# A change to a kernel

A Trainium2 kernel in raw Bass. Each change is traced through the code before it is run; then its result is given, and at the end why.

## The inputs

From the reference program:

~~~python
D_MODEL = 1024
BATCH = 1
SEQ = 256
DEPTH = 2
N_MIXERS = 2
N_GLA_LAYERS = (DEPTH + 1) // 2
N_ATTN_LAYERS = DEPTH // 2
GRID_W = 64
GLA_HEADS = 4
GLA_KEY_DIM = D_MODEL // 2
GLA_VAL_DIM = D_MODEL
GLA_DK = GLA_KEY_DIM // GLA_HEADS
GLA_DV = GLA_VAL_DIM // GLA_HEADS
GLA_GATE_RANK = 16
GLA_GATE_NORMALIZER = 16.0
GLA_CHUNK = 64
GLA_IN_DIM = 2 * GLA_KEY_DIM + 2 * GLA_VAL_DIM + 2 * GLA_GATE_RANK
ATTN_HEAD_DIM = 128
ATTN_Q_HEADS = D_MODEL // ATTN_HEAD_DIM
ATTN_KV_HEADS = 2
ATTN_GROUP = ATTN_Q_HEADS // ATTN_KV_HEADS
ATTN_QKV_DIM = (ATTN_Q_HEADS + 2 * ATTN_KV_HEADS) * ATTN_HEAD_DIM
QUERY_BLOCK = 128
ROPE_THETA = 10000.0
ROPE_PAIRS_PER_AXIS = ATTN_HEAD_DIM // 4
D_FF = 2816
CONV_WIDTH = 3
NORM_EPS = 1e-6
DEPTH_2 = 1
D_CONV = 1024
CONV_WIDTH_2 = 31
RWKV_HEAD = 64
RWKV_HEADS = D_MODEL // RWKV_HEAD
D_RWKV = RWKV_HEADS * RWKV_HEAD
DECAY_LORA = 64
AAA_LORA = 64
TS_WIDTH = 3 * D_RWKV + DECAY_LORA + AAA_LORA
RMS_EPS = 1e-6
LN_EPS = 1e-5
def setup_inputs(seed=0):
    out = dict(first_inputs(seed))
    for name, value in second_inputs(seed + 1).items():
        if name != "x":
            out[name + "_2"] = value
    return out
def setup_inputs(seed=0):
    import zlib
    import numpy as np
    out = dict(_drawn_inputs(seed))
    spreads = {}
    factors = {'norm_mix': 4.296,
     'norm_ffn': 5.729,
     'gla_b_gate_f': 2.891,
     'gla_b_gate_b': 2.954,
     'gla_norm': 8.0,
     'attn_q_norm': 23.378,
     'attn_k_norm': 28.658,
     'ffn_b_conv': 5.969,
     'ada_b_2': 8.0,
     'norm_g_2': 3.24,
     'conv_b_2': 64.0,
     'conv_ln_g_2': 64.0,
     'conv_ln_b_2': 64.0,
     'rwkv_w2_2': 64.0,
     'rwkv_a0_2': 8.0,
     'rwkv_a2_2': 3.282,
     'rwkv_k_k_2': 64.0,
     'rwkv_k_a_2': 8.0,
     'rwkv_gn_g_2': 52.12,
     'rwkv_gn_b_2': 64.0}
    for name, (base, spread) in spreads.items():
        noise = np.random.default_rng([zlib.crc32(name.encode()), seed]).standard_normal(out[name].shape)
        drawn = base * np.exp(spread * noise) if base else spread * noise
        out[name] = __import__('jax').numpy.asarray(drawn.astype(out[name].dtype))
    for name, factor in factors.items():
        out[name] = (out[name] * factor).astype(out[name].dtype)
    return out
~~~

## The kernel

This version passes the check below. Parts that the changes do not touch are left out, as marked.

~~~python
from contextlib import ExitStack
import numpy as np
import concourse.bass as bass
from concourse import mybir
F32 = mybir.dt.float32
F32R = mybir.dt.float32r
I32 = mybir.dt.int32
ALU = mybir.AluOpType
ACT = mybir.ActivationFunctionType
AX_X = mybir.AxisListType.X
P = 128
D = 1024
T = 256
KT = D // P
# ... lines 15 to 20 left out
RING = 3
BW = 256
# ... lines 23 to 27 left out
N_GIN = 0
# ... lines 29 to 31 left out
N_AOUT = N_QKV + 6
# ... lines 33 to 52 left out
NAME_AT = {_n: _item for _item, _n in PLACE.items()}
# ... lines 54 to 72 left out
NV = _at
# ... lines 74 to 81 left out
NCST = _at
def constants():
# ... lines 84 to 100 left out
    for lev in range(6):
        a, b = np.arange(P)[:, None], np.arange(64)[None, :]
        h, a = 1 << lev, a % 64
        lo, hi = (a, b) if lev == 0 else (b, a)
# ... lines 105 to 111 left out
class Chain:
    def __init__(self, eng, sem):
        self.eng, self.sem, self.n, self.turn = eng, sem, 0, None
    def done(self, ins):
        ins.then_inc(self.sem, 1)
        self.n += 1
# ... lines 118 to 120 left out
    def all(self, back=0):
        self.eng.wait_ge(self.sem, self.value(back))
    def step(self, ins):
        self.done(ins)
        self.all()
# ... lines 126 to 131 left out
def program(nc, a, out):
    with ExitStack() as ctx:
# ... lines 134 to 136 left out
        def sem(name):
            if name not in sems:
                sems[name] = ctx.enter_context(nc.semaphore(name))
            return sems[name]
        X = sb("x", [P, KT, T])
        HF = sb("hf", [P, KT, T])
        xh_at = nc.sbuf_base + -nc.sbuf_base % 32
        XP = sb("x_parts", [P, 2, KT, T], F32R)
        XH, XL = XP[:, 0, :, :], XP[:, 1, :, :]
# ... lines 146 to 149 left out
        GH, GL = GP[:, 0, :, :], GP[:, 1, :, :]
        RAW = sb("raw", [P, RING, KT, BW])
        WP = sb("w_parts", [P, 2, RING, KT, BW], F32R)
        WH, WL = WP[:, 0, :, :, :], WP[:, 1, :, :, :]
# ... lines 154 to 156 left out
        CYL, CYH = (CYP[:, part, 0:KT * T].rearrange("p (k t) -> p k t", k=KT) for part in range(2))
        CYP = CYP[:, :, 0:KT * T].rearrange("p a (k t) -> p a k t", k=KT)
        YH = nc.alloc_sbuf_tensor_at("rwkv_y_hi", [P, KT, T], F32R, offset=big_at + 8 * T * 4)[:]
# ... lines 160 to 167 left out
        WLH = nc.alloc_sbuf_tensor_at("w_lora_hi", [P, KT, P], F32R, offset=big_at + 57 * T * 4)[:]
        WLL = nc.alloc_sbuf_tensor_at("w_lora_lo", [P, KT, P], F32R, offset=big_at + 24 * T * 4)[:]
        V = sb("vecs", [P, NV])
        C = sb("consts", [P, NCST])
        U = sb("u", [P, 2, 2, T + 2])
        RS = sb("rs", [P, T])
        small = sb("small", [P, 64])
        mod = sb("mod", [P, 32])
        LNR = sb("ln_rstd_tile", [P, T])
# ... lines 177 to 179 left out
        eps_rms, eps_ln, eps_gn, half_ln = (C[:, NCST - 4 + j:NCST - 3 + j] for j in range(4))
        UPS = [ctx.enter_context(nc.psum_tensor(f"banks{2 * i}{2 * i + 1}", [P, 2, 512], F32))[:] for i in range(2)]
        PS = [UPS[i // 2][:, i % 2, :] for i in range(4)]
# ... lines 183 to 187 left out
        def vec(name, j=0, n=1):
            return V[:, COL[name] + j:COL[name] + j + n]
        ident, ones, blk = cst("ident"), cst("ones"), cst("blk")
        def big(j, n=KT):
            return BIG[:, j, 0:n, :]
        BT = BIG[:, :, :, :].rearrange("p j k t -> p (j k) t")
# ... lines 194 to 197 left out
        raw_landed = [sem(f"raw_landed{i}") for i in range(RING)]
        w_hi_ready, w_lo_ready, block_done = sem("w_hi_ready"), sem("w_lo_ready"), sem("block_done")
# ... lines 200 to 205 stand in the diff
            act.wait_ge(raw_landed[n % RING], 16 * (n // RING + 1) + 16 * i)
            if n >= RING:
                act.wait_ge(block_done, n - RING + 1 + RING * i)
            nc.scalar.activation(WH[:, n % RING, :, :], RAW[:, n % RING, :, :], ACT.Copy)\
                .then_inc(w_hi_ready, 1)
        def split_lo(eng, n, i=0):
            eng.wait_ge(w_hi_ready, n + 1 + RING * i)
            eng.tensor_tensor(WL[:, n % RING, :, :], RAW[:, n % RING, :, :],
                              WH[:, n % RING, :, :].bitcast(F32), ALU.subtract).then_inc(w_lo_ready, 1)
        def load(sp, n, src, i=0):
            if n >= RING:
                sp.wait_ge(w_lo_ready, n - RING + 1 + RING * i)
# ... lines 218 to 220 left out
            sp.dma_start(dst, src).then_inc(raw_landed[n % RING], 16)
        def split_hi_half(act, n, half):
            if half == 0:
                act.wait_ge(raw_landed[n % RING], 16 * (n // RING + 1))
                act.wait_ge(block_done, n - RING + 1)
            ks = slice(4 * half, 4 * half + 4)
            ins = nc.scalar.activation(WH[:, n % RING, ks, :], RAW[:, n % RING, ks, :], ACT.Copy)
            if half:
                ins.then_inc(w_hi_ready, 1)
        def split_lo_half(dve, n, half):
            if half == 0:
                dve.wait_ge(w_hi_ready, n + 1)
            ks = slice(4 * half, 4 * half + 4)
            ins = nc.vector.tensor_tensor(WL[:, n % RING, ks, :], RAW[:, n % RING, ks, :],
                                          WH[:, n % RING, ks, :].bitcast(F32), ALU.subtract)
            if half:
                ins.then_inc(w_lo_ready, 1)
        def cols(w, c0):
            return w[:, c0:c0 + BW].rearrange("(k p) n -> p k n", p=P)
# ... lines 240 to 247 left out
        def product(pe, n, bank, xh, xl, i=0, moving_weights=False, ready=None, between_halves=None):
# ... lines 249 to 264 left out
            last.then_inc(block_done, 1)
        def halved(pe, n, bank, i=0, ready=None):
            pe.wait_ge(w_lo_ready, n + 1 + RING * i)
# ... lines 268 to 277 left out
            last.then_inc(block_done, 1)
# ... lines 279 to 285 left out
        w_r = sb("w_r", [P, KT, 32])
        w_up = BT[:, 48:52, :].rearrange("p (d a) t -> p d (a t)", d=2)
        w_lora = BT[:, 24:28, :].rearrange("p a (b c) -> p (a b) c", c=128)
# ... lines 289 to 291 left out
        @block.sync
# ... lines 293 to 307 stand in the diff
                .then_inc(sem("late_consts_landed"), 16)
            columns(a["gla_w_in"], N_GIN + 9, 9 * BW, 3)
            columns(a["gla_w_out"], N_GOUT, 0, 4)
# ... lines 311 to 327 left out
            sp.wait_ge(sem("attn_split"), QH)
            sp.dma_start(w_lora, w_in[:, 6 * D:6 * D + P].rearrange("(k p) n -> p k n", p=P))\
                .then_inc(sem("lora_landed"), 16)
            sp.dma_start(w2a2[0:64, :], a["rwkv_w2_2"]).then_inc(sem("lora_landed"), 16)
            sp.dma_start(w2a2[64:128, :], a["rwkv_a2_2"]).then_inc(sem("lora_landed"), 16)
# ... lines 333 to 336 left out
            for n in range(N_L3, N_END):
# ... lines 338 to 340 left out
                if (name, j) == ("val", 0):
                    sp.wait_ge(sem("normed"), 20)
# ... lines 343 to 361 left out
        ATT = sb("att", [P, 2, P])
# ... lines 363 to 401 left out
        LORA, Z = RS, ATT[:, :, :].rearrange("p a t -> p (a t)")
# ... lines 403 to 407 left out
        S8 = tiles(55, 8)
        CONV = HF
        GT = sb("gate_tiles", [P, 2, 2, T])
        TAPS = 31 * KT
        CSUM = U[:, 0, :, 0:T]
# ... lines 413 to 419 left out
                .then_inc(sem("rank_landed"), 16)
# ... lines 421 to 424 left out
                    pool.dma_start(w_up[rows, d, :], a[name]).then_inc(sem("rank_landed"), 16)
# ... lines 426 to 440 left out
        def put_blocks(s, names, last=24):
# ... lines 442 to 461 left out
        for k, q in enumerate((0, 1, 3, 5, 6, 7, 9)):
# ... lines 463 to 466 left out
            put_at(q // 24 - 1, q % 24, ("taps", TAPS * k // TAP_SLOTS, TAPS * (k + 1) // TAP_SLOTS))
# ... lines 468 to 479 stand in the diff
                s = n % RING
                for m in range(2):
                    for k in range(KT):
                        if m == 0 and k % 2 == 0:
                            pe.wait_ge(sem("early_split"), 4 * i + k // 2 + 1)
                        last = three(PS[bank][:, m * T:(m + 1) * T], WH[:, s, k, m * P:(m + 1) * P],
                                     WL[:, s, k, m * P:(m + 1) * P], eh[:, k, :], el[:, k, :], k == 0, k == KT - 1)
                        if m == 0 and k % 2:
                            pe.wait_ge(sem("squares_ready"), 4 * i + k // 2 + 1)
# ... lines 489 to 491 left out
                            if k == KT - 1:
                                summed.then_inc(sem("square_sums"), 1)
                last.then_inc(block_done, 1)
# ... lines 495 to 499 left out
            def mlp(layer, n0, e0):
                g0 = layer * (FI + 1)
                def ready(k):
# ... lines 503 to 509 left out
                def down(n, s, i=0, first=False, last=False):
                    pe.wait_ge(w_lo_ready, n + 1 + RING * i)
                    wh = WH[:, n % RING, :, :].rearrange("p (k c) n -> p k (c n)", k=2)
                    wl = WL[:, n % RING, :, :].rearrange("p (k c) n -> p k (c n)", k=2)
                    for k, m in [(k, m) for ms in ((range(4), range(4, 8)) if last else (range(8),))
# ... lines 515 to 522 left out
                            nc.tensor.matmul(ps, wh[:, k, ms], GH[:, gk, :], start=start, stop=False,
                                             skip_group_check=True)
                            nc.tensor.matmul(ps, wh[:, k, ms], GL[:, gk, :], start=False, stop=False,
                                             skip_group_check=True)
                            ins = nc.tensor.matmul(ps, wl[:, k, ms], GH[:, gk, :], start=False, stop=stop,
                                                   skip_group_check=True)
                            if stop and m in (1, 3, 5):
                                ins.then_inc(sem("down_summed"), 1)
                    ins.then_inc(block_done, 1)
# ... lines 532 to 541 left out
            def start_product(n):
                eh, el = EARLY[0]
                pe.wait_ge(w_lo_ready, n + 1)
                for m in range(2):
                    ms = slice(m * P, (m + 1) * P)
                    for k in range(KT):
# ... lines 548 to 561 stand in the diff
                                         skip_group_check=True)
# ... lines 563 to 582 stand in the diff
                    last = nc.tensor.matmul(PS[4 + 2 * d + h // 2][:, (h % 2) * T:(h % 2 + 1) * T],
                                            w_up[:, d, h * P:(h + 1) * P], RANK, start=True, stop=True)
                last.then_inc(sem("gate_logits"), 1)
            start_product(N_GIN + 1)
            for j in range(2, 8):
                if j >= RING:
                    pe.wait_ge(evacuated, E_GIN + j - RING + 1)
                product(pe, N_GIN + j, bank_of(N_GIN + j), XH, XL, moving_weights=j >= 4,
                        ready=normed_tile if j == 2 else None)
# ... lines 592 to 642 left out
            def gla_gate(j, m):
                n = N_GIN + 8 + j
                if m == 0:
                    pe.wait_ge(w_lo_ready, n + 1)
# ... lines 647 to 651 left out
                if m:
                    last.then_inc(block_done, 1)
# ... lines 654 to 661 left out
            def gla_out_part(j, first, last):
                n = N_GOUT + j
                if first == 0:
                    pe.wait_ge(w_lo_ready, n + 1)
                for k in range(first, last):
                    if k % 2 == 0:
                        pe.wait_ge(sem("gla_out_split"), k // 2 + 1)
                    for m in range(2):
                        ms = slice(m * P, (m + 1) * P)
                        ps, wh, wl = PS[bank_of(n)][:, m * T:(m + 1) * T], WH[:, n % RING, k, ms], WL[:, n % RING, k, ms]
                        nc.tensor.matmul(ps, wh, GH[:, k, :], start=k == 0 and m == 0, stop=False, skip_group_check=True)
                        nc.tensor.matmul(ps, wh, GL[:, k, :], start=False, stop=False, skip_group_check=True)
                        done = nc.tensor.matmul(ps, wl, GH[:, k, :], start=False, stop=k == KT - 1,
# ... lines 675 to 681 stand in the diff
            for h in range(GH_):
                gla_gate(h, 0)
# ... lines 684 to 742 left out
            def out_part(j, pair):
                n = N_AOUT + j
                if pair == 0 and j < RING:
# ... lines 746 to 752 stand in the diff
                pe.wait_ge(sem("attn_split"), 2 * pair + 2)
                for k in (2 * pair, 2 * pair + 1):
                    for m in range(2):
                        ps = PS[bank_of(n)][:, m * T:(m + 1) * T]
                        wh, wl = (w[:, n % RING, k, m * P:(m + 1) * P] for w in (WH, WL))
                        nc.tensor.matmul(ps, wh, GH[:, k, :], start=k == 0 and m == 0, stop=False,
                                         skip_group_check=True)
                        nc.tensor.matmul(ps, wh, GL[:, k, :], start=False, stop=False, skip_group_check=True)
                        last = nc.tensor.matmul(ps, wl, GH[:, k, :], start=False, stop=k == KT - 1,
                                                skip_group_check=True)
                if pair == 3:
                    last.then_inc(block_done, 1)
            def half_of(j, m):
                n = N_QKV + j
                if m == 0:
                    pe.wait_ge(w_lo_ready, n + 1)
# ... lines 769 to 782 left out
                if m:
                    last.then_inc(block_done, 1)
# ... lines 785 to 849 left out
                            pe.wait_ge(sem("early_split"), 16 + k // 2 + 1)
# ... lines 851 to 853 left out
                            pe.wait_ge(sem("squares_ready"), 16 + k // 2 + 1)
# ... lines 855 to 858 left out
                                sums_done.then_inc(sem("square_sums"), 1)
# ... lines 860 to 881 left out
            def operands(n, m, k):
                s, ms = n % RING, slice(m * P, (m + 1) * P)
                hi, lo = {"cout": (CYH, CYL), "rout": (YH, XL), "out": (GH, GL)}.get(NAME_AT[n][0], (XH, XL))
                return (PS[bank_of(n)][:, m * T:(m + 1) * T], WH[:, s, k, ms], WL[:, s, k, ms], hi[:, k, :],
                        lo[:, k, :])
            def unit(n, u):
                if u == 0:
                    pe.wait_ge(w_lo_ready, n + 1)
# ... lines 890 to 895 left out
                if u == 7:
                    last.then_inc(block_done, 1)
            def rout_part(j, k):
                n = N_ROUT + j
                if k == 0:
                    pe.wait_ge(w_lo_ready, n + 1)
                    bank_freed(n)
                pe.wait_ge(sem("rwkv_split"), k + 1)
                for m in range(2):
                    ps, wh, wl, xh, xl = operands(n, m, k)
                    nc.tensor.matmul(ps, wh, xh, start=k == 0 and m == 0, stop=False, skip_group_check=True)
                    nc.tensor.matmul(ps, wh, xl, start=False, stop=False, skip_group_check=True)
                    last = nc.tensor.matmul(ps, wl, xh, start=False, stop=k == KT - 1, skip_group_check=True)
                if k == KT - 1:
                    last.then_inc(block_done, 1)
            def whole(n):
                for u in range(8):
# ... lines 913 to 925 stand in the diff
            def slot(s, r):
# ... lines 927 to 932 left out
                        ln(item[1])
# ... lines 934 to 940 stand in the diff
                    pe.wait_ge(sem("gn_rstd"), p - 3)
                if p >= 2:
                    pe.wait_ge(sem("y_ready"), 5 * (p - 1))
                nc.tensor.matmul(PS[2][:, 0:T], w2a2[0:64, p * P:(p + 1) * P], LORA[0:64, :],
                                 start=True, stop=True)
                nc.tensor.matmul(PS[6][:, 0:T], w2a2[64:128, p * P:(p + 1) * P], LORA[64:128, :],
# ... lines 947 to 956 left out
            def gn(p, r):
# ... lines 958 to 964 stand in the diff
                sc = SC[p % 2]
# ... lines 966 to 977 left out
                elif r == 1:
# ... lines 979 to 991 left out
                    for rows, other in ACROSS:
                        nc.tensor.matmul(PS[4][other, 0:T], ident[rows, rows], XT0[rows, :], start=True, stop=False,
                                         skip_group_check=True)
# ... lines 995 to 1031 left out
            def chain(p, r):
# ... lines 1033 to 1035 left out
                if hop == 0:
# ... lines 1037 to 1052 left out
                    if c:
                        for rows in HEADS:
                            nc.tensor.matmul(PS[7][rows, oc], ST[rows, :], kr[rows, 1, c, :], start=False, stop=False,
                                             skip_group_check=True)
# ... lines 1057 to 1064 left out
                else:
# ... lines 1066 to 1070 left out
                    if c < NC - 1:
                        for x in range(2):
                            for rows in HEADS:
                                last = nc.tensor.matmul(PS[3][rows, 128:192], TK[p % 2][rows, c, x, :],
                                                        uv[x][rows, c, :], start=x == 0, stop=x == 1,
                                                        skip_group_check=True)
# ... lines 1077 to 1129 left out
                    pe.wait_ge(sem("squares_ready"), 20 + k + 1)
                    last = nc.tensor.matmul(PS[3][:, 0:T], ones, HF[:, k, :], start=k == 0, stop=k == KT - 1)
                last.then_inc(sem("square_sums"), 1)
# ... lines 1133 to 1142 left out
        def _(act):
# ... lines 1144 to 1148 left out
            def rsqrt(dst, sums, scale, eps, name):
                ch.step(nc.scalar.activation(dst, sums, ACT.Ln, scale=scale, bias=eps))
                nc.scalar.activation(dst, dst, ACT.Exp, scale=-0.5).then_inc(sem(name), 1)
# ... lines 1152 to 1156 left out
                        .then_inc(sem("squares_ready"), 1)
# ... lines 1158 to 1169 left out
                        .then_inc(sem("squares_ready"), 1)
            def norm_split(i, last=False, then=None, modulate=False):
                logs_and_exps()
                act.wait_ge(sem("square_sums"), i + 1)
# ... lines 1174 to 1200 left out
            def mlp(layer, n0):
# ... lines 1202 to 1215 left out
                def turn(i, down_split):
# ... lines 1217 to 1220 left out
                    act.wait_ge(block_done, n0 + 2 + RING * i)
# ... lines 1222 to 1228 left out
                for m, (convolved, count) in enumerate((("gate_half", layer + 1), ("gate_convolved", g0 + FI))):
# ... lines 1230 to 1232 left out
                    nc.scalar.activation(GH[:, 2 + m, :], HID[:, m, :], ACT.Copy).then_inc(sem("hidden_hi"), 1)
                split_hi(act, n0 + 3 * FI + 1)
            logs_and_exps()
            for g in range(4):
                act.wait_ge(sem(f"x_landed{g}"), 16 if g else 32)
                nc.scalar.activation(HF[:, 2 * g:2 * g + 2, :], X[:, 2 * g:2 * g + 2, :], ACT.Square)\
                    .then_inc(sem("squares_ready"), 1)
                for k in (2 * g, 2 * g + 1):
# ... lines 1241 to 1251 stand in the diff
            def normed_hi(g):
                act.wait_ge(sem("normed"), g + 1)
# ... lines 1254 to 1265 stand in the diff
                ch.step(nc.scalar.activation(TMP8[:, ds, :], TMP8[:, ds, :], ACT.Exp, scale=-1.0))
                nc.scalar.activation(TMP8[:, ds, :], TMP8[:, ds, :], ACT.Ln, bias=1.0).then_inc(sem("softplus_ready"), 1)
            for d in range(2):
                act.wait_ge(sem("gate_logits"), d + 1)
                name = "gla_b_gate_b" if d else "gla_b_gate_f"
# ... lines 1271 to 1277 stand in the diff
                n = N_GIN + 2 + j
                act.wait_ge(evacuated, E_GIN + 2 + j)
                act.wait_ge(block_done, n + 1)
                nc.scalar.activation(K[:, 2 * j:2 * j + 2, :], PS[bank_of(n)][:, :].rearrange("p (m t) -> p m t", m=2),
                                     ACT.Copy).then_inc(evacuated, 1)
            def decays(d):
                ds = slice(4 * d, 4 * d + 4)
                act.wait_ge(sem("gla_sums_ready"), d + 1)
                nc.scalar.activation(QD[:, ds, :], HF[:, ds, :], ACT.Exp, scale=1.0 / 16).then_inc(sem("gla_exps"), 1)
                nc.scalar.activation(KI[:, ds, :], HF[:, ds, :], ACT.Exp, scale=-1.0 / 16).then_inc(sem("gla_exps"), 1)
# ... lines 1288 to 1297 left out
            for j in range(4):
                n = N_GIN + 4 + j
                act.wait_ge(block_done, n + 1)
# ... lines 1301 to 1305 left out
            def turn_taken(h):
# ... lines 1307 to 1311 left out
                nc.scalar.activation(KET[h % 2], PS[4][:, :], ACT.Copy).then_inc(sem("ket_taken"), 1)
# ... lines 1313 to 1434 left out
            act.wait_ge(raw_landed[(N_AOUT + 3) % RING], 16 * ((N_AOUT + 3) // RING + 1))
            act.wait_ge(block_done, N_AOUT + 3 - RING + 1)
            for half, ready in enumerate((half_hi_ready, w_hi_ready)):
                s, ks = (N_AOUT + 3) % RING, slice(4 * half, 4 * half + 4)
                nc.scalar.activation(WH[:, s, ks, :], RAW[:, s, ks, :], ACT.Copy).then_inc(ready, 1)
# ... lines 1440 to 1452 left out
            early(4, lambda k: mod[:, 24 + k:25 + k])
# ... lines 1454 to 1468 stand in the diff
            loaded = [""]
# ... lines 1470 to 1473 left out
            def take_block(n):
# ... lines 1475 to 1478 left out
                act.wait_ge(block_done, n + 1)
# ... lines 1480 to 1496 left out
                elif name == "val":
                    act.wait_ge(sem("zeroed"), 3)
                    nc.scalar.activation(U31[:, js, 30:], ps, ACT.Copy).then_inc(evacuated, 1)
# ... lines 1500 to 1508 left out
                elif name == "gc":
                    act.wait_ge(sem("bonus_kept"), 2 * j + 2)
                    act.wait_ge(sem("v_turned"), 2 * j + 2)
                    table(name)
# ... lines 1513 to 1530 stand in the diff
                        split_hi_half(act, item[1], item[2])
# ... lines 1532 to 1540 left out
            def rwkv_y_hi(p):
                act.wait_ge(sem("rwkv_y"), p + 1)
                nc.scalar.activation(YH[:, p, :], R_[:, p, :], ACT.Copy).then_inc(sem("rwkv_y_hi"), 1)
# ... lines 1544 to 1660 left out
                nc.scalar.activation(HF[:, k, :], XB[:, k, :], ACT.Square).then_inc(sem("squares_ready"), 1)
# ... lines 1662 to 1665 left out
            act.wait_ge(sem("square_sums"), 6)
            rsqrt(RS, PS[3][:, 0:T], 1.0 / D, eps_rms, "rstd_ready")
        @block.vector
        def _(dve):
            ch = Chain(dve, sem("dve_steps"))
            v = nc.vector
            def spread(ap, shape):
                return ap.broadcast_to(shape)
# ... lines 1674 to 1695 left out
            def early_low(i, g, w):
# ... lines 1697 to 1704 left out
                ins.then_inc(sem("early_split"), 1)
            def times_rstd(dst, bank):
                v.tensor_tensor(dst, PS[bank][:, :].rearrange("p (m t) -> p m t", m=2),
                                spread(RS.unsqueeze(1), [P, 2, T]), ALU.mult).then_inc(evacuated, 1)
            def lo(n):
                if n < N_END:
                    split_lo(dve, n)
            def lo_by_halves(n):
                for half, ready in enumerate((half_lo_ready, w_lo_ready)):
                    s, ks = n % RING, slice(4 * half, 4 * half + 4)
# ... lines 1715 to 1721 stand in the diff
                for j in range(4):
                    if j == 2:
                        early_low(early[0], 0, early[1])
                    if n0 + j + 2 == N_AOUT + 3:
                        lo_by_halves(n0 + j + 2)
                    elif lo_from <= j < 3:
                        lo(n0 + j + 2)
                    dve.wait_ge(block_done, n0 + j + 1)
                    ps = PS[bank_of(n0 + j)][:, :].rearrange("p (m t) -> p m t", m=2)
                    d = dst[:, 2 * j:2 * j + 2, :]
                    v.tensor_tensor(d, d, ps, ALU.add).then_inc(out_added, 1)
# ... lines 1733 to 1738 left out
            def first_val(n0):
                dve.wait_ge(block_done, n0 + 1)
                times_rstd(U[:, 0, :, 1:T + 1], 2)
            def mlp(layer, n0, e0, early=None):
# ... lines 1743 to 1839 left out
                for q in range(4):
                    if q < 3:
                        dve.wait_ge(sem("down_summed"), 3 * layer + q + 1)
                    else:
                        dve.wait_ge(block_done, n0 + 3 * FI)
# ... lines 1845 to 1854 left out
            for at, value in ((eps_rms, EPS), (eps_ln, LN_EPS), (eps_gn, GN_EPS), (half_ln, 0.5 * float(np.log(65536.0)))):
                ch.done(v.memset(at, value))
            ch.done(v.memset(ATT[:, :, :], 0.0))
            ch.done(v.memset(U[:, :, :, 0:1], 0.0))
            ch.step(v.memset(U[:, :, :, T + 1:T + 2], 0.0))
# ... lines 1860 to 1874 stand in the diff
                    ins = v.scalar_tensor_tensor(HF[:, k, :], X[:, k, :], vec("norm_mix", k), RS[:, :], ALU.mult, ALU.mult)
                ins.then_inc(sem("normed"), 1)
            def normed_low(g):
                gs = slice(2 * g, 2 * g + 2)
# ... lines 1879 to 1881 left out
            def queries(j):
                n = N_GIN + j
                dve.wait_ge(block_done, n + 1)
                v.scalar_tensor_tensor(Q[:, 2 * j:2 * j + 2, :], PS[bank_of(n)][:, :].rearrange("p (m t) -> p m t", m=2),
                                       float(P) ** -0.5, spread(RS.unsqueeze(1), [P, 2, T]), ALU.mult, ALU.mult)\
                    .then_inc(evacuated, 1)
            normed_pair(0)
# ... lines 1889 to 1904 stand in the diff
            def log_sums(d):
                ds = slice(4 * d, 4 * d + 4)
                dve.wait_ge(sem("softplus_ready"), d + 1)
                ch.step(v.scalar_tensor_tensor(LA[:, ds, :], LA[:, ds, :], 0.0, TMP8[:, ds, :], ALU.min, ALU.subtract))
# ... lines 1909 to 2120 left out
            def scaled(j):
                banks = ((2, 1), (4, 5))[j]
                dve.wait_ge(block_done, N_L3 + j + 1)
                for m in range(2):
                    v.tensor_copy(SHIFTED[:, 2 * j + m:2 * j + m + 1], PS[banks[m]][:, T:T + 1])
                    v.tensor_scalar(U[:, j, m, 0:1], PS[banks[m]][:, T:T + 1], -1.0, None, ALU.mult)
                    ins = v.tensor_tensor(U[:, j, m, 1:T + 1], PS[banks[m]][:, 0:T], RS, ALU.mult)
# ... lines 2128 to 2134 stand in the diff
                dve.wait_ge(evacuated, taken(N_L3 + j))
                for m in range(2):
                    ins = v.scalar_tensor_tensor(RKV[:, 8 * j + m, :], U[:, j, m, 0:T], vec("rwkv_mu_2", 8 * j + m),
                                                 RKV[:, 8 * j + m, :], ALU.mult, ALU.add)
# ... lines 2139 to 2145 stand in the diff
                .then_inc(sem("lora_steps"), 1)
            use_shifted(1)
            dve.wait_ge(sem("shifted"), 2)
            ch.done(v.memset(U[:, :, :, 0:1], 0.0))
# ... lines 2150 to 2155 left out
            def use_block(n):
# ... lines 2157 to 2168 left out
                    v.tensor_tensor(U31[:, js, 30:], U31[:, js, 30:], GT[:, j % 2, :, :], ALU.mult)\
                        .then_inc(sem("gate_applied"), 1)
# ... lines 2171 to 2177 stand in the diff
                    dve.sem_inc(sem("conv_y"), 1)
                elif name == "cout":
                    dve.wait_ge(block_done, n + 1)
                    v.tensor_tensor(GC[:, js, :], GC[:, js, :], PS[bank_of(n)][:, :].rearrange("p (m t) -> p m t", m=2),
                                    ALU.mult).then_inc(sem("cout_used"), 1)
            def rwkv_y_lo(first, last):
                dve.wait_ge(sem("rwkv_y_hi"), last)
                v.tensor_tensor(XL[:, first:last, :], R_[:, first:last, :], YH[:, first:last, :].bitcast(F32),
                                ALU.subtract).then_inc(sem("rwkv_split"), last - first)
            tap_at = []
            def taps(first, last):
                for u in range(first, last):
# ... lines 2190 to 2196 left out
                    else:
                        dve.wait_ge(sem("dve_steps"), tap_at[u - 2])
                        ins = v.scalar_tensor_tensor(CONV[:, k, :], U31[:, k, j:j + T], vec("conv_k_2", KT * j + k),
                                                     CONV[:, k, :], ALU.mult, ALU.add)
                    ch.done(ins)
# ... lines 2202 to 2208 stand in the diff
                ch.done(v.tensor_tensor(CSUM, CSUM, CONV[:, 4:6, :], ALU.add))
            def ln(step):
                if step == 1:
                    dve.wait_ge(sem("ln_sums"), 1)
# ... lines 2213 to 2230 stand in the diff
                        split_lo_half(dve, item[1], item[2])
                    elif item[0] == "use":
                        use_block(item[1])
                    elif item[0] == "conv_y_lo":
                        js = slice(2 * item[1], 2 * item[1] + 2)
# ... lines 2236 to 2419 left out
~~~

## The check

Each version is built for the chip and then run in the instruction-level simulator with its race detector on. The run must end, and the outputs must be finite and agree with the reference within bounds. A version can fail by a data race, a semaphore race, a deadlock, NaN or inf, wrong values, a read of memory that it has not written, or a refusal by the build. The simulator fills memory that was never written with NaN and refuses most reads of bytes that still belong to an earlier tile.

## Change 1, to the kernel above

~~~diff
--- before.py
+++ after.py
@@ -200,6 +200,7 @@
         evacuated = sem("evacuated")
         out_added = sem("out_added")
         consts_landed = sem("consts_landed")
+        quarter_landed = [sem(f"quarter_landed{g}") for g in range(3)] + [raw_landed[N_GIN]]
         half_hi_ready, half_lo_ready = sem("half_hi_ready"), sem("half_lo_ready")
         first_ones = LNR[:, 0:P]
         def split_hi(act, n, i=0):
@@ -293,15 +294,15 @@
         def _(sp):
             sp.dma_start(V[:, 0:KT], a["vecs"][:, 0:KT]).then_inc(sem("x_landed0"), 16)
             for g in range(4):
-                sp.dma_start(X[:, 2 * g:2 * g + 2, :], a["x"][:, 2 * g:2 * g + 2, :]).then_inc(sem(f"x_landed{g}"), 16)
-            for half, landed in enumerate((sem("first_half_landed"), raw_landed[N_GIN])):
-                ks = slice(4 * half, 4 * half + 4)
-                sp.dma_start(RAW[:, N_GIN, ks, :], cols(a["gla_w_in"], 0)[:, ks, :]).then_inc(landed, 16)
-            sp.dma_start(V[:, KT:], a["vecs"][:, KT:]).then_inc(consts_landed, 16)
+                ks = slice(2 * g, 2 * g + 2)
+                sp.dma_start(X[:, ks, :], a["x"][:, ks, :]).then_inc(sem(f"x_landed{g}"), 16)
+                sp.dma_start(RAW[:, N_GIN, ks, :], cols(a["gla_w_in"], 0)[:, ks, :]).then_inc(quarter_landed[g], 16)
             def columns(w, n0, c0, count):
                 for j in range(count):
                     load(sp, n0 + j, cols(w, c0 + j * BW))
-            columns(a["gla_w_in"], N_GIN + 1, BW, 2)
+            columns(a["gla_w_in"], N_GIN + 1, BW, 1)
+            sp.dma_start(V[:, KT:], a["vecs"][:, KT:]).then_inc(sem("vecs_landed"), 16)
+            columns(a["gla_w_in"], N_GIN + 2, 2 * BW, 1)
             sp.dma_start(C[:, 0:MIXER_CONSTS], a["consts"][:, 0:MIXER_CONSTS]).then_inc(consts_landed, 16)
             columns(a["gla_w_in"], N_GIN + 3, 3 * BW, 6)
             sp.dma_start(C[:, MIXER_CONSTS:NCST - 4], a["consts"][:, MIXER_CONSTS:NCST - 4])\
@@ -468,12 +469,13 @@
         put(4, 10, ("three_pairs",))
         @block.tensor
         def _(pe):
-            def sums(i, ones=ones):
-                for g in range(4):
-                    pe.wait_ge(sem("squares_ready"), 4 * i + g + 1)
-                    for k in (2 * g, 2 * g + 1):
-                        last = nc.tensor.matmul(PS[3][:, 0:T], ones, HF[:, k, :], start=k == 0, stop=k == KT - 1)
-                last.then_inc(sem("square_sums"), 1)
+            def first_sums(g):
+                pe.wait_ge(sem("squares_ready"), g + 1)
+                for k in (2 * g, 2 * g + 1):
+                    last = nc.tensor.matmul(PS[3][:, 0:T], first_ones, HF[:, k, :], start=k == 0, stop=k == KT - 1,
+                                            skip_group_check=True)
+                if g == 3:
+                    last.then_inc(sem("square_sums"), 1)
             def early_product(i, n, bank):
                 eh, el = EARLY[i]
                 pe.wait_ge(w_lo_ready, n + 1)
@@ -548,14 +550,15 @@
                         last = three(PS[bank_of(n)][:, m * T:(m + 1) * T], WH[:, n % RING, k, ms],
                                      WL[:, n % RING, k, ms], eh[:, k, :], el[:, k, :], k == 0, k == KT - 1)
                 last.then_inc(block_done, 1)
-            def first_product():
+            def first_quarter(g):
                 eh, el = EARLY[0]
                 s, bank = N_GIN % RING, bank_of(N_GIN)
-                for k in range(KT):
-                    if k == 0:
-                        pe.wait_ge(half_lo_ready, 1)
-                    elif k == KT // 2:
-                        pe.wait_ge(w_lo_ready, N_GIN + 1)
+                pe.wait_ge(sem("early_split"), g + 1)
+                if g < 3:
+                    pe.wait_ge(half_lo_ready, g + 1)
+                else:
+                    pe.wait_ge(w_lo_ready, N_GIN + 1)
+                for k in (2 * g, 2 * g + 1):
                     for m in range(2):
                         ms, ps = slice(m * P, (m + 1) * P), PS[bank][:, m * T:(m + 1) * T]
                         nc.tensor.matmul(ps, WH[:, s, k, ms], eh[:, k, :], start=k == 0 and m == 0, stop=False,
@@ -563,20 +566,23 @@
                         nc.tensor.matmul(ps, WH[:, s, k, ms], el[:, k, :], start=False, stop=False, skip_group_check=True)
                         last = nc.tensor.matmul(ps, WL[:, s, k, ms], eh[:, k, :], start=False, stop=k == KT - 1,
                                                 skip_group_check=True)
-                last.then_inc(block_done, 1)
+                if g == 3:
+                    last.then_inc(block_done, 1)
             def normed_tile(k):
                 if k % 2 == 0:
                     pe.wait_ge(sem("rms_split"), k // 2 + 1)
             pe.wait_ge(sem("zeroed"), 2)
-            sums(0, first_ones)
+            for g in range(3):
+                first_sums(g)
+                first_quarter(g)
+            first_sums(3)
             pe.wait_ge(sem("rank_on_dve"), 1)
             for k in range(KT):
                 rows = slice(32 * (k % 4), 32 * (k % 4) + 32)
                 last = nc.tensor.matmul(PS[7][rows, 0:T], w_r[:, k, :], X[:, k, :], start=k < 4, stop=k >= 4,
                                         skip_group_check=True)
             last.then_inc(sem("rank_rows"), 1)
-            pe.wait_ge(sem("early_split"), 4)
-            first_product()
+            first_quarter(3)
             pe.wait_ge(sem("rank_on_dve"), 2)
             for d in range(2):
                 for h in range(GH_):
@@ -675,7 +681,7 @@
                                                 skip_group_check=True)
                 if last == KT:
                     done.then_inc(block_done, 1)
-            pe.wait_ge(consts_landed, 32)
+            pe.wait_ge(consts_landed, 16)
             pe.wait_ge(sem("gla_decayed"), 1)
             pe.wait_ge(evacuated, E_GIN + 8)
             gla_scores(0)
@@ -746,7 +752,7 @@
                     pe.wait_ge(w_lo_ready, n + 1)
                     pe.wait_ge(evacuated, E_QKV + 4 + j)
                 elif pair == 0:
-                    pe.wait_ge(half_lo_ready, 2)
+                    pe.wait_ge(half_lo_ready, 4)
                     pe.wait_ge(out_added, 5)
                 elif pair == 2 and j == RING:
                     pe.wait_ge(w_lo_ready, n + 1)
@@ -913,13 +919,13 @@
                     unit(n, u)
             def ln(step):
                 if step == 0:
-                    pe.wait_ge(sem("conv_done"), 1)
+                    pe.wait_ge(sem("ln_on_dve"), 1)
                     pe.wait_ge(sem("gn_rstd"), 5)
                     for m in range(2):
                         last = nc.tensor.matmul(PS[2][:, 0:T], ones, CSUM[:, m, :], start=m == 0, stop=m == 1)
                     last.then_inc(sem("ln_sums"), 1)
                 if step == 3:
-                    pe.wait_ge(sem("ln_steps"), 2)
+                    pe.wait_ge(sem("ln_on_dve"), 3)
                     for m in range(2):
                         last = nc.tensor.matmul(PS[2][:, 0:T], ones, S8[:, m, :], start=m == 0, stop=m == 1)
                     last.then_inc(sem("ln_sums"), 1)
@@ -934,7 +940,7 @@
             def cols64(c):
                 return slice(c * CH, (c + 1) * CH)
             def pre_activations(p):
-                pe.wait_ge(sem("lora_ready"), 1)
+                pe.wait_ge(sem("lora_on_act"), 3)
                 if p:
                     pe.wait_ge(sem("bonus_kept"), p)
                 if p >= 4:
@@ -958,7 +964,7 @@
                 if r == 9:
                     pe.wait_ge(sem("bonus_kept"), min(8, p + 4))
                     if p >= 5:
-                        pe.wait_ge(sem("ln_rstd"), 1)
+                        pe.wait_ge(sem("ln_on_act"), 2)
                     pe.wait_ge(sem("gn_squares"), p + 1)
                     nc.tensor.matmul(PS[2][:, 0:T], blk, GNS, start=True, stop=True).then_inc(sem("gn_sums"), 1)
             def middle(p, r):
@@ -1241,11 +1247,10 @@
                     ins = nc.scalar.activation(EARLY[0][0][:, k, :], X[:, k, :], ACT.Identity,
                                                scale=vec("norm_mix", k))
                 ins.then_inc(sem("early_hi"), 1)
-            for half, (landed, ready) in enumerate(((sem("first_half_landed"), half_hi_ready),
-                                                    (raw_landed[N_GIN], w_hi_ready))):
-                ks = slice(4 * half, 4 * half + 4)
-                act.wait_ge(landed, 16)
-                nc.scalar.activation(WH[:, N_GIN, ks, :], RAW[:, N_GIN, ks, :], ACT.Copy).then_inc(ready, 1)
+                act.wait_ge(quarter_landed[g], 16)
+                ks = slice(2 * g, 2 * g + 2)
+                nc.scalar.activation(WH[:, N_GIN, ks, :], RAW[:, N_GIN, ks, :], ACT.Copy)\
+                    .then_inc(half_hi_ready if g < 3 else w_hi_ready, 1)
             act.wait_ge(sem("zeroed"), 2)
             act.wait_ge(sem("square_sums"), 1)
             rsqrt(RS, PS[3][:, 0:T], 1.0 / D, eps_rms, "rstd_ready")
@@ -1254,12 +1259,10 @@
                 nc.scalar.activation(XH[:, 2 * g:2 * g + 2, :], HF[:, 2 * g:2 * g + 2, :], ACT.Copy)\
                     .then_inc(sem("rms_hi"), 1)
             normed_hi(0)
+            split_hi(act, N_GIN + 1)
             normed_hi(1)
-            split_hi(act, N_GIN + 1)
             normed_hi(2)
-            normed_hi(3)
-            split_hi(act, N_GIN + 2)
-            act.wait_ge(consts_landed, 32)
+            act.wait_ge(sem("vecs_landed"), 16)
             def log_terms(d):
                 ds = slice(4 * d, 4 * d + 4)
                 ch.step(nc.scalar.activation(TMP8[:, ds, :], LA[:, ds, :], ACT.Abs))
@@ -1271,7 +1274,11 @@
                 for h in range(GH_):
                     last = nc.scalar.activation(LA[:, 4 * d + h, :], PS[4 + 2 * d + h // 2][:, (h % 2) * T:(h % 2 + 1) * T],
                                                 ACT.Identity, bias=vec(name, h))
-                ch.step(last)
+                ch.done(last)
+                if d == 0:
+                    split_hi(act, N_GIN + 2)
+                    normed_hi(3)
+                ch.all()
                 log_terms(d)
                 split_hi(act, N_GIN + 3 + d)
             def keys_taken(j):
@@ -1454,15 +1461,15 @@
             split_hi(act, N_L3 + 2)
             norm_split(4, modulate=True)
             act.wait_ge(sem("lora_landed"), 48)
-            nc.scalar.activation(WLH, w_lora, ACT.Copy).then_inc(sem("lora_hi"), 1)
+            nc.scalar.activation(WLH, w_lora, ACT.Copy).then_inc(sem("lora_on_act"), 1)
             take_shifted(0)
             split_hi(act, N_L3 + 3)
             take_shifted(1)
             act.wait_ge(sem("lora_rows"), 1)
-            nc.scalar.activation(Z, PS[3][:, 0:T], ACT.Copy).then_inc(sem("lora_taken"), 1)
+            nc.scalar.activation(Z, PS[3][:, 0:T], ACT.Copy).then_inc(sem("lora_on_act"), 1)
             split_hi(act, N_L3 + 4)
             act.wait_ge(sem("lora_steps"), 2)
-            nc.scalar.activation(LORA[0:64, :], LORA[0:64, :], ACT.Tanh).then_inc(sem("lora_ready"), 1)
+            nc.scalar.activation(LORA[0:64, :], LORA[0:64, :], ACT.Tanh).then_inc(sem("lora_on_act"), 1)
             def split_hi_whole(n):
                 split_hi_half(act, n, 0)
                 split_hi_half(act, n, 1)
@@ -1513,18 +1520,18 @@
                     nc.scalar.activation(GC[:, js, :], ps, ACT.Sigmoid).then_inc(evacuated, 1)
             def ln(step):
                 if step == 2:
-                    act.wait_ge(sem("ln_steps"), 1)
-                    nc.scalar.activation(S8, CONV, ACT.Square).then_inc(sem("ln_squares"), 1)
+                    act.wait_ge(sem("ln_on_dve"), 2)
+                    nc.scalar.activation(S8, CONV, ACT.Square).then_inc(sem("ln_on_act"), 1)
                 if step == 4:
                     table("log_exp")
                     act.wait_ge(sem("ln_sums"), 2)
                     rsqrt(LNR, PS[2][:, 0:T], 1.0 / D, eps_ln, "ln_rstd")
                 if step == 6:
-                    act.wait_ge(sem("conv_normed"), 1)
+                    act.wait_ge(sem("ln_on_dve"), 4)
                     table("silu")
                     for g in range(KT):
                         ins = nc.scalar.activation(CONV[:, g, :], CONV[:, g, :], ACT.Silu, bias=vec("conv_ln_b_2", g))
-                    ins.then_inc(sem("conv_silu"), 1)
+                    ins.then_inc(sem("ln_on_act"), 1)
             def slot(s, r):
                 for item in between.get((s, r), ()):
                     if item[0] == "hi":
@@ -1715,7 +1722,7 @@
                     if half:
                         dve.wait_ge(w_hi_ready, n + 1)
                     else:
-                        dve.wait_ge(half_hi_ready, 2 if n else 1)
+                        dve.wait_ge(half_hi_ready, 4)
                     v.tensor_tensor(WL[:, s, ks, :], RAW[:, s, ks, :], WH[:, s, ks, :].bitcast(F32), ALU.subtract)\
                         .then_inc(ready, 1)
             def add_projection(n0, a0, dst, early, lo_from=0):
@@ -1860,15 +1867,21 @@
             dve.sem_inc(sem("zeroed"), 1)
             eh, el = EARLY[0]
             for g in range(4):
+                ks = slice(2 * g, 2 * g + 2)
                 dve.wait_ge(sem("early_hi"), g + 1)
                 for k in (2 * g, 2 * g + 1):
                     ins = v.scalar_tensor_tensor(el[:, k, :], X[:, k, :], vec("norm_mix", k), eh[:, k, :].bitcast(F32),
                                                  ALU.mult, ALU.subtract)
                 ins.then_inc(sem("early_split"), 1)
-            dve.wait_ge(sem("rank_landed"), 9 * 16)
-            v.tensor_tensor(w_r[:, :, :], w_r[:, :, :], spread(vec("norm_mix", 0, KT).unsqueeze(2), [P, KT, 32]),
-                            ALU.mult).then_inc(sem("rank_on_dve"), 1)
-            lo_by_halves(N_GIN)
+                if g == 3:
+                    dve.wait_ge(sem("rank_landed"), 9 * 16)
+                    v.tensor_tensor(w_r[:, :, :], w_r[:, :, :], spread(vec("norm_mix", 0, KT).unsqueeze(2), [P, KT, 32]),
+                                    ALU.mult).then_inc(sem("rank_on_dve"), 1)
+                    dve.wait_ge(w_hi_ready, N_GIN + 1)
+                else:
+                    dve.wait_ge(half_hi_ready, g + 1)
+                v.tensor_tensor(WL[:, N_GIN, ks, :], RAW[:, N_GIN, ks, :], WH[:, N_GIN, ks, :].bitcast(F32),
+                                ALU.subtract).then_inc(half_lo_ready if g < 3 else w_lo_ready, 1)
             dve.wait_ge(sem("rstd_ready"), 1)
             def normed_pair(g):
                 for k in (2 * g, 2 * g + 1):
@@ -1889,16 +1902,16 @@
             dve.wait_ge(sem("rank_rows"), 1)
             v.tensor_tensor(RANK, PS[7][:, 0:T], RS[:, :], ALU.mult).then_inc(sem("rank_on_dve"), 1)
             normed_pair(1)
+            normed_pair(2)
+            lo(N_GIN + 1)
             normed_low(0)
-            normed_pair(2)
+            normed_pair(3)
             normed_low(1)
-            normed_pair(3)
-            lo(N_GIN + 1)
+            lo(N_GIN + 2)
             queries(0)
             normed_low(2)
             normed_low(3)
-            lo(N_GIN + 2)
-            dve.wait_ge(consts_landed, 32)
+            dve.wait_ge(consts_landed, 16)
             def chunks(ap):
                 return ap.rearrange("p k (c t) -> p (k c) t", t=CH)
             shape = [P, 16, CH]
@@ -2128,7 +2141,7 @@
                 ins.then_inc(sem("first_scaled"), 1)
             norm(4, last_mix, modulate=True)
             scaled(0)
-            dve.wait_ge(sem("lora_hi"), 1)
+            dve.wait_ge(sem("lora_on_act"), 1)
             v.tensor_tensor(WLL, w_lora, WLH.bitcast(F32), ALU.subtract).then_inc(sem("lora_steps"), 1)
             scaled(1)
             def use_shifted(j):
@@ -2139,7 +2152,7 @@
                 ins.then_inc(sem("shifted"), 1)
             use_shifted(0)
             lo(N_L3 + 3)
-            dve.wait_ge(sem("lora_taken"), 1)
+            dve.wait_ge(sem("lora_on_act"), 2)
             v.tensor_tensor(LORA[:, 1:T], Z[:, 0:T - 1], Z[:, 1:T], ALU.subtract)
             ch.step(v.tensor_scalar(LORA[:, 0:1], Z[:, 0:1], -1.0, None, ALU.mult))
             v.scalar_tensor_tensor(LORA, LORA, vec("rwkv_mu_2", 24), Z, ALU.mult, ALU.add)\
@@ -2171,7 +2184,7 @@
                 elif name == "og":
                     dve.wait_ge(evacuated, taken(n))
                     if j == 0:
-                        dve.wait_ge(sem("conv_silu"), 1)
+                        dve.wait_ge(sem("ln_on_act"), 3)
                     v.tensor_tensor(CONV[:, js, :], CONV[:, js, :], GT[:, j % 2, :, :], ALU.mult)\
                         .then_inc(sem("gate_applied"), 1)
                     dve.wait_ge(sem("gate_applied"), 4 + j + 1)
@@ -2202,7 +2215,7 @@
                     tap_at.append(ch.n)
                 if last == TAPS:
                     ch.all()
-                    v.tensor_tensor(CSUM, CSUM, CONV[:, 6:8, :], ALU.add).then_inc(sem("conv_done"), 1)
+                    v.tensor_tensor(CSUM, CSUM, CONV[:, 6:8, :], ALU.add).then_inc(sem("ln_on_dve"), 1)
             def three_pairs_added():
                 dve.wait_ge(sem("dve_steps"), tap_at[3 * 62 - 1])
                 ch.step(v.tensor_tensor(CSUM, CONV[:, 0:2, :], CONV[:, 2:4, :], ALU.add))
@@ -2213,18 +2226,18 @@
                     for g in range(KT):
                         ins = v.scalar_tensor_tensor(CONV[:, g, :], PS[2][:, 0:T], -1.0 / D, CONV[:, g, :],
                                                      ALU.mult, ALU.add)
-                    ins.then_inc(sem("ln_steps"), 1)
+                    ins.then_inc(sem("ln_on_dve"), 1)
                 if step == 3:
-                    dve.wait_ge(sem("ln_squares"), 1)
+                    dve.wait_ge(sem("ln_on_act"), 1)
                     ch.step(v.tensor_tensor(S8[:, 0:4, :], S8[:, 0:4, :], S8[:, 4:8, :], ALU.add))
                     v.tensor_tensor(S8[:, 0:2, :], S8[:, 0:2, :], S8[:, 2:4, :], ALU.add)\
-                        .then_inc(sem("ln_steps"), 1)
+                        .then_inc(sem("ln_on_dve"), 1)
                 if step == 5:
-                    dve.wait_ge(sem("ln_rstd"), 1)
+                    dve.wait_ge(sem("ln_on_act"), 2)
                     for g in range(KT):
                         ins = v.scalar_tensor_tensor(CONV[:, g, :], CONV[:, g, :], vec("conv_ln_g_2", g), LNR,
                                                      ALU.mult, ALU.mult)
-                    ins.then_inc(sem("conv_normed"), 1)
+                    ins.then_inc(sem("ln_on_dve"), 1)
             def slot(s, r):
                 for item in between.get((s, r), ()):
                     if item[0] == "lo":
~~~

### Trace

1. Hunks in order.
 - `quarter_landed`: three new semaphores plus `raw_landed[N_GIN]`.
 - Sync queue: `X` and block 0 of `RAW` land in quarters. `V[:, KT:]` moves after block 1 and signals `vecs_landed`. Block 2 follows it.
 - PE: `sums` becomes `first_sums(g)` on PS[3], and `first_product` becomes `first_quarter(g)`. They interleave.
 - PE waits: `consts_landed` 32 becomes 16, and `half_lo_ready` 2 becomes 4.
 - PE `ln`: `conv_done` and `ln_steps` become `ln_on_dve`. `lora_ready` becomes `lora_on_act` 3. In `gn`, `ln_rstd` 1 becomes `ln_on_act` 2.
 - ACT: the splits of block 0 are quartered, `split_hi` and `normed_hi` are reordered, and `vecs_landed` is waited on. The bias step becomes `done`, extra work, `all`.
 - ACT lora and ln: names are merged into `lora_on_act` and `ln_on_act`.
 - DVE: `lo_by_halves` waits for 4. Block 0's low parts go by quarter, the first norm is reordered, `consts_landed` is 16, and lora and ln names are merged.

2. Quarter loads. With N_GIN = 0, quarters 0 to 2 each put 16 on their own semaphore, and quarter 3 puts 16 on `raw_landed[0]`. ACT waits `quarter_landed[g]`, 16. A later `load` of block 3 waits `w_lo_ready` 1, which DVE posts at g = 3 after its earlier quarters. Its `split_hi` expects 16 * 2 on `raw_landed[0]`, and the total is 16 + 16. The counts agree.

3. Half counters. `half_hi_ready` receives 1 at g = 0, 1, 2, then one from half 0 of block N_AOUT + 3, giving 4. DVE waits g + 1 for g = 0..2, and `dve.wait_ge(half_hi_ready, 4)` in `lo_by_halves`. `half_lo_ready` likewise reaches 3, then 4, and PE waits g + 1 and later 4. Block 0's last quarter gives `w_hi_ready` 1 and `w_lo_ready` 1, so later n + 1 waits keep their numbers.

4. Does the interleaved start hang?
 - g = 0: ACT squares, writes `early_hi`, then waits for the quarter and casts. DVE waits `early_hi` 1, posts `early_split` 1, waits `half_hi_ready` 1 and posts `half_lo_ready` 1. PE waits `squares_ready` 1, `early_split` 1 and `half_lo_ready` 1.
 - g = 1 and 2 repeat this with one more each.
 - g = 3: DVE posts `early_split` 4, waits `rank_landed` 144, posts `rank_on_dve` 1, then waits `w_hi_ready` 1. PE runs `first_sums(3)`, waits `rank_on_dve` 1, issues the rank rows, then `first_quarter(3)`. No cycle exists.

5. PSUM during the interleave. `first_sums` accumulates in PS[3] with start only at k = 0. `first_quarter` uses `bank_of(N_GIN)` with start only at k = 0 and m = 0. Were the two one bank, that start would clear the bits of the sums. The body of `bank_of` is left out, so nothing is concluded against it. ACT reads PS[3] only after `square_sums` 1, posted at g = 3.

6. Can the reordered first norm stall?
 - DVE: pair 0, `rank_rows`, RANK, pairs 1 and 2, `lo(1)`, `normed_low(0)`, pair 3, `normed_low(1)`, `lo(2)`, `queries(0)`.
 - ACT: hi 0, `split_hi(1)`, hi 1, hi 2, `vecs_landed`, `gate_logits` 1, biases, `split_hi(2)`, hi 3.
 - `lo(1)` needs `w_hi_ready` 2, which ACT posts after hi 0 only. Hi 2 needs `normed` 3, posted before `lo(1)`. `lo(2)` needs `split_hi(2)`, which needs `gate_logits` 1. PE reaches that after `rank_on_dve` 2, posted before pair 1. Hi 3 needs `normed` 4 from pair 3, before `lo(2)`.
 - The bias results are still covered by `ch.all()` before `log_terms`.

7. Constants. `consts_landed` now gets 16 from the `C` DMA alone, so 16 is its full count. ACT waits `vecs_landed` before its first bias from the late part of `V`. DVE drops that wait, yet `log_sums` waits `softplus_ready`, which ACT posts after `vecs_landed`, so later DVE reads are ordered. Any reads of `V` on the pool queue would be in lines left out.

8. Lora chain. `lora_on_act` gets 1 at WLH, 2 at Z and 3 at Tanh, all on ACT in order. DVE waits 1 and 2 and PE waits 3. Each value names one event, so this merge holds.

9. `ln_on_dve`. Producers: the final CSUM add gives 1, step 1 gives 2, step 3 gives 3, step 5 gives 4. Waits: PE step 0 wants 1, ACT step 2 wants 2, PE step 3 wants 3, ACT step 6 wants 4. All match.

10. `ln_on_act`. Expected meaning: squares 1, rstd 2, silu 3. Producers: step 2 has `.then_inc(sem("ln_on_act"), 1)`, giving 1. Step 4 is still `rsqrt(LNR, PS[2][:, 0:T], 1.0 / D, eps_ln, "ln_rstd")`, and `rsqrt` ends `.then_inc(sem(name), 1)`. Since `sem` keys by name, that raises `ln_rstd`, a different semaphore. Step 6 raises `ln_on_act` once more, to 2 at most.

11. Could step 6 run first and supply the 2? ACT step 6 begins `act.wait_ge(sem("ln_on_dve"), 4)`. The fourth increment is DVE step 5's, and DVE step 5 begins `dve.wait_ge(sem("ln_on_act"), 2)`. DVE waits for ACT's silu and ACT waits for DVE's step 5. This is a closed cycle on every schedule. PE has the same wait, `pe.wait_ge(sem("ln_on_act"), 2)`, in `gn` for p >= 5. The `og` use wants 3, which the printed producers never reach. No printed line raises `ln_on_act` elsewhere.

12. Weighing. The quarter pipeline, half counters, lora merge and `ln_on_dve` count out. The layer norm of the convolution does not: its rstd is still announced on `ln_rstd`, which no changed wait reads, while DVE step 5 and PE wait for a second `ln_on_act`. That is certain. Bank choice and pool reads of `V` remain only possible faults in unseen lines. The forecast is a deadlock at the convolution's layer norm.

Verdict before the run: it deadlocks (chance of passing: 3 in 100).

### Result

The version deadlocked.

~~~text
DeadlockException: Deadlock detected!
simulate(): machine quiescent with 63 timeline(s) still parked — deadlock:
  core 0 I-11584: parked on SemWait { wait: SyncWait { sync_type: semaphore, id: 211, ant_name: Some("ln_on_act"), wait_mode: sem_ge_imm, wait_value: Some(2), wait_reg: None }, receive_overhead_ns: 7 }
  core 0 I-11781: parked on SemWait { wait: SyncWait { sync_type: semaphore, id: 96, ant_name: Some("barrier_Pool_Activation_PE_DVE_SP_gather"), wait_mode: sem_ge_imm, wait_value: Some(4), wait_reg: None }, receive_overhead_ns: 8 }
  core 0 I-285: parked on SemWait { wait: SyncWait { sync_type: semaphore, id: 104, ant_name: Some("w_lo_ready"), wait_mode: sem_ge_imm, wait_value: Some(126), wait_reg: None }, receive_overhead_ns: 0 }
[cut]
~~~

## Trying a fix

Steps 10 and 11 found this fault: the park on `ln_on_act` at wait value 2 is the wait whose increment `rsqrt` still sends to `ln_rstd`. The message is cut and does not name the engine. Naming `ln_on_act` in that call supplies the second increment and lets silu give 3.

~~~diff
--- before.py
+++ after.py
@@ -1526,5 +1526,5 @@
                     table("log_exp")
                     act.wait_ge(sem("ln_sums"), 2)
-                    rsqrt(LNR, PS[2][:, 0:T], 1.0 / D, eps_ln, "ln_rstd")
+                    rsqrt(LNR, PS[2][:, 0:T], 1.0 / D, eps_ln, "ln_on_act")
                 if step == 6:
                     act.wait_ge(sem("ln_on_dve"), 4)
~~~

The squares, the rstd and the silu then raise `ln_on_act` to 1, 2 and 3 in ACT's order, which matches the waits of DVE step 3, DVE step 5 with PE's `gn`, and the `og` use. The new risk is a left-out line that still waits on `ln_rstd`, or a race or wrong value later in the run that the deadlock hid. The start of the kernel already ran past its reordered part, so both weigh little. Chance of passing: 88 in 100.

The patched version passed the check.

The pass confirms that the one name was what stopped the run. It also shows that no left-out line, the risk named in the forecast, still hangs on `ln_rstd`. It does not prove the quarter loads, the moved constants or any other hunk separately, and the patched version was not run on a chip. The patch cures the fault and gives up nothing of the change: no wait is added or moved.

## Why change 1 failed

The deciding rule comes from the code: a wait needs increments on its own semaphore, and `sem` keys by name. Before the change, the waits on `ln_rstd` matched the string that step 4 passes to `rsqrt`, and that protected these lines. A chip would hang too; the Trainium skill's page "Debugging Trainium Hangs" gives unsatisfiable semaphore waits as a cause (not run on a chip).

The trace in hindsight. Steps 10 and 11 decided it.

Step 5 left `bank_of(N_GIN)` open because its body is not printed. Step 7 left open whether the pool queue reads `V`. The patched version keeps both the interleaved start and the moved load of `V`, and it passed, so neither fails the check there; that settles nothing about the chip. Step 11's "No printed line raises `ln_on_act` elsewhere" was rightly limited to printed lines, and the one-name repair fits it.

To carry over. When several semaphores are merged into one counter, list every producer with its running total, including those whose semaphore name is passed as a string to a helper such as `rsqrt`, and check that each wait's value is reached without an increment that lies behind that same wait.
